# A change to a kernel

A Trainium2 kernel in raw Bass. Each change is traced through the code before it is run; then its result is given, and at the end why.

## The inputs

From the reference program:

~~~python
D_MODEL = 1024
BATCH = 1
SEQ = 512
DEPTH = 2
DEC_BATCH = 8
DEC_SEQ = 16
PAST_LEN = 256
CHUNK = 64
N_A = DEPTH // 2
N_B = DEPTH - N_A
HEAD_A = 64
H_A = D_MODEL // HEAD_A
LORA_DECAY = 64
LORA_AAA = 64
LORA_GATE = 128
HEAD_B = 64
H_B = D_MODEL // HEAD_B
D_B = H_B * HEAD_B
D_FF = -(-8 * D_MODEL // (3 * 256)) * 256
QBLK = 128
RMS_EPS = 1e-5
GN_EPS = 64e-5
SCALE = HEAD_B ** -0.5
F32 = jnp.float32
kernel_name = 'rwkv7_fox_yoco_stream_step'
_drawn_inputs = setup_inputs
def setup_inputs(seed: int = 0) -> dict:
    key = jax.random.key(seed)
    ks = iter(jax.random.split(key, 48))
    nrm = lambda shape, scale: scale * jax.random.normal(next(ks), shape, jnp.float32)
    uni = lambda shape, lo, hi: jax.random.uniform(next(ks), shape, jnp.float32, lo, hi)
    D = D_MODEL
    return {
        'x_prompt': nrm((BATCH, SEQ, D), 1.0),
        'x_sample': nrm((DEC_BATCH, DEC_SEQ, D), 1.0),
        'state_shift': nrm((N_A, DEC_BATCH, D), 1.0),
        'state_wkv': nrm((N_A, DEC_BATCH, H_A, HEAD_A, HEAD_A), 0.5),
        'cache_k': nrm((DEC_BATCH, PAST_LEN, H_B, HEAD_B), 1.0),
        'cache_v': nrm((DEC_BATCH, PAST_LEN, H_B, HEAD_B), 1.0),
        'cache_logf': jax.nn.log_sigmoid(uni((DEC_BATCH, PAST_LEN, H_B), 1.0, 4.0)),
        'ln1_g': 1.0 + nrm((DEPTH, D), 0.02),
        'ln2_g': 1.0 + nrm((DEPTH, D), 0.02),
        'w_gate': nrm((DEPTH, D, D_FF), D ** -0.5),
        'w_up': nrm((DEPTH, D, D_FF), D ** -0.5),
        'w_down': nrm((DEPTH, D_FF, D), D_FF ** -0.5),
        'mu': uni((N_A, 6, D), 0.0, 1.0),
        'w_r': nrm((N_A, D, D), D ** -0.5),
        'w_k': nrm((N_A, D, D), D ** -0.5),
        'w_v': nrm((N_A, D, D), D ** -0.5),
        'w_o': nrm((N_A, D, D), D ** -0.5),
        'w0': uni((N_A, D), -5.0, 1.0),
        'w1': nrm((N_A, D, LORA_DECAY), D ** -0.5),
        'w2': nrm((N_A, LORA_DECAY, D), 0.1 * LORA_DECAY ** -0.5),
        'a0': nrm((N_A, D), 0.5),
        'a1': nrm((N_A, D, LORA_AAA), D ** -0.5),
        'a2': nrm((N_A, LORA_AAA, D), 0.1 * LORA_AAA ** -0.5),
        'g1': nrm((N_A, D, LORA_GATE), D ** -0.5),
        'g2': nrm((N_A, LORA_GATE, D), LORA_GATE ** -0.5),
        'k_k': 0.85 + nrm((N_A, D), 0.02),
        'k_a': 1.0 + nrm((N_A, D), 0.02),
        'r_k': nrm((N_A, H_A, HEAD_A), 0.1),
        'lnx_g': 1.0 + nrm((N_A, D), 0.02),
        'lnx_b': nrm((N_A, D), 0.02),
        'kv_g': 1.0 + nrm((D,), 0.02),
        'w_kvf': nrm((D, 2 * D_B + H_B), D ** -0.5),
        'b_f': uni((H_B,), 1.0, 4.0),
        'w_q': nrm((N_B, D, D_B), D ** -0.5),
        'w_ob': nrm((N_B, D_B, D), D_B ** -0.5),
        'final_g': 1.0 + nrm((D,), 0.02),
    }
def setup_inputs(seed=0):
    import zlib
    import numpy as np
    out = dict(_drawn_inputs(seed))
    spreads = {}
    factors = {'ln2_g': 2.987,
     'w1': 8.0,
     'w2': 8.0,
     'k_k': 8.794,
     'k_a': 2.703,
     'lnx_g': 4.817,
     'lnx_b': 4.442,
     'kv_g': 2.771,
     'final_g': 8.655,
     'cache_k': 3.299,
     'cache_v': 2.954,
     'cache_logf': 8.0}
    for name, (base, spread) in spreads.items():
        noise = np.random.default_rng([zlib.crc32(name.encode()), seed]).standard_normal(out[name].shape)
        drawn = base * np.exp(spread * noise) if base else spread * noise
        out[name] = __import__('jax').numpy.asarray(drawn.astype(out[name].dtype))
    for name, factor in factors.items():
        out[name] = (out[name] * factor).astype(out[name].dtype)
    return out
~~~

## The kernel

This version passes the check below. Parts that the changes do not touch are left out, as marked.

~~~python
import numpy as np
D = 1024
P = 128
NF = D // P
TP = 512
NS = 8
TS = 16
T = TP + NS * TS
HALF = T // 2
NT = T // P
NPT = TP // P
HD = 64
NH = D // HD
PAST = 256
FFT = (12, 10)
CW = 256
# ... lines 17 to 33 left out
def tables():
# ... lines 35 to 42 left out
    same = row // TS == col // TS
# ... lines 44 to 47 left out
    half = np.arange(P // 2)[None, :]
# ... lines 49 to 51 left out
    keep = np.ones(T)
# ... lines 53 to 67 left out
def chunk_stream():
# ... lines 69 to 72 left out
    def ffn(layer):
        out, at = [], 0
# ... lines 75 to 84 left out
def build(nc, src, dst):
# ... lines 86 to 88 left out
    MUL, ADD, SUB, MAX = ALU.mult, ALU.add, ALU.subtract, ALU.max
# ... lines 90 to 94 left out
        def __call__(self, name, shape, dt=F32, rows=P):
# ... lines 96 to 174 left out
    assert rec.at <= rings_at
    slot_size = 4 * NF * CW
    def in_ring(part):
        return Space(rings_at + part, 229344)
    ring0 = in_ring(0)
    s_ar = ring0("s_ar", [2, 2, NS * TS])
    s_from = ring0("s_from", [2, 2, NS * TS], rows=HD)
    inv_n = ring0("inv_n", [NT, P])
    inv_t = in_ring(2 * slot_size - 4 * 2 * NT * P)("inv_t", [2, NT, 2, P])
    bk_tok = in_ring(4 * slot_size - 4 * 2 * NT * P)("bk_tok", [2, NT, 2, P])
    off = in_ring(4 * slot_size + 4 * 2 * NT * P)("off", [2, NT, HD])
    merge_tab = in_ring(4 * slot_size + 4 * 2 * NT * P + 4 * 2 * NT * HD)("merge_tab", [TABLE_W - MERGE_AT])
    packed = in_ring(4 * slot_size + 4 * 2 * NT * P + 4 * 2 * NT * HD + 4 * (TABLE_W - MERGE_AT))
    inv_f = packed("inv_f", [NT, 2, HD])
    gram_f = packed("gram_f", [2, NT, HD])
    key_t = Space(rkv_at, rkv_end)("key_t", [NF, T])
    query_t = Space(rkv_at + 4 * NF * T, rkv_end)("query_t", [NF, T])
    past = Space(rkv_end, arena_at)
# ... lines 193 to 198 stand in the diff
    log_l = Space(work_at + 12 * T, rings_at)("log_l", [T], rows=2 * NH)
    fox = Space(work_at, work_at + 4 * 6 * T)
    key_decay = fox("key_decay", [2, 2, TP])
    past_decay = fox("past_decay", [2, PAST + P])
    prob2 = fox("prob2", [2, TP])
    fox = Space(work_at + 4 * 6 * T, rings_at)
    logf = fox("logf", [T], rows=2 * NH)
    c_new = fox("c_new", [T], rows=2 * NH)
    s_mask = fox("s_mask", [NS, P])
# ... lines 208 to 216 stand in the diff
    ring5 = in_ring(5 * slot_size)
    prob_t = ring5("prob_t", [2, 2, TP])
# ... lines 219 to 225 stand in the diff
        if lo >= MERGE_AT:
            return merge_tab[0:rows, lo - MERGE_AT:hi - MERGE_AT]
        return table[0:rows, lo:hi]
    def col(name, k):
        n = VECTORS.index(name)
        return vec[:, n, k:k + 1]
    ident = tab("ident")
    def pair_of(bank, rows=P, n=HALF):
# ... lines 234 to 237 left out
    def S(name):
        if name not in semaphores:
            semaphores[name] = nc.alloc_semaphore(name)
        return semaphores[name]
# ... lines 242 to 260 left out
    def read(ins, key):
        ins.then_inc(bank_read[place[key][0]], 1)
    def emptied(eng, key):
        bank, n, _ = place[key]
        eng.wait_ge(bank_read[bank], n + 1)
# ... lines 266 to 275 left out
    C_R, C_L, C_K, C_V, C_O = (first_of[w] for w in ("w_r", "w_lora", "w_k", "w_v", "w_o"))
    C_KV, C_F, C_Q, C_OB = (first_of[w] for w in ("w_kv", "w_f", "w_q", "w_ob"))
# ... lines 278 to 378 left out
    UNITS = [u for g in range(NF)
             for u in (("p", g, 3), ("s", g, 0), ("p", g, 2), ("s", g, 1), ("p", g, 1), ("p", g, 0))]
    NU = len(UNITS)
    unit = {u: i for i, u in enumerate(UNITS)}
    LAST_SAMPLE = unit["s", NS - 1, 1]
    def unit_keys(i):
        kind, _, n = UNITS[i]
        return PAST + P if kind == "s" else (n + 1) * P
    def is_sample(i):
        return UNITS[i][0] == "s"
    def out_key(i):
        kind, a, n = UNITS[i]
# ... lines 391 to 410 left out
    class Chain:
        def __init__(self, eng, name):
            self.eng, self.sem, self.n = eng, S(name), 0
        def mark(self, ins):
            ins.then_inc(self.sem, 1)
# ... lines 416 to 421 left out
    def load_chunk(sp, c):
        w, i, n = stream[c]
        if c >= 2:
            sp.wait_ge(S("w_lo_made"), c - 1)
        sp.dma_start(raw[:, c % 2, 0:n], src[w][i]).then_inc(S(f"raw{c % 2}_in"), 16)
# ... lines 427 to 433 left out
    for l in (0, 1):
        for part, tiles in enumerate(FFT):
            for n in range(tiles):
                chunk_end[C_GU[l][part] + n] = filled_at("lin", C_GU[l][part] + n, 3)
            for mc in range(D // CW):
# ... lines 439 to 441 left out
    user_end = {"w": filled_at("low", 0), "a": filled_at("low", 1), "g": filled_at("low", 2),
                "r": chunk_end[C_L - 1], "k": chunk_end[C_V - 1], "v": chunk_end[C_O - 1], "o": chunk_end[C_O + 3],
                "ffn0": chunk_end[C_GU[0][1] + FFT[1] - 1], "kv": chunk_end[C_F], "q": chunk_end[C_OB - 1],
                "ob": chunk_end[C_OB + 3]}
    def wait_chunk_used(eng, c):
        eng.wait_ge(*chunk_end[c])
    def make_hi(act, c):
        n = stream[c][2]
        act.wait_ge(S(f"raw{c % 2}_in"), 16 * (c // 2 + 1))
# ... lines 451 to 453 left out
    def make_lo(dve, c):
        n = stream[c][2]
        dve.wait_ge(S("w_hi_made"), c + 1)
        dve.tensor_tensor(w_lo[:, c % 2, 0:n], raw[:, c % 2, 0:n], w_hi[:, c % 2, 0:n].bitcast(F32), SUB) \
           .then_inc(S("w_lo_made"), 1)
    def three(pe, out, w, wl, x, xl, start, stop):
        pe.matmul(out, w, x, start=start, stop=False)
        pe.matmul(out, w, xl, start=False, stop=False)
        return pe.matmul(out, wl, x, start=False, stop=stop)
    def chunk_views(c, tiles=NF, width=CW):
        n = tiles * width
        return (w_hi[:, c % 2, 0:n].rearrange("p (k n) -> p k n", k=tiles),
# ... lines 466 to 473 stand in the diff
        if c in FIRST_CHUNKS or LAST_CHUNKS.get(user) == c:
            pe_by_tiles(pe, c, user, 0, NF)
            return
        hi, lo = chunk_views(c)
        xh, xl = x_of(user)
        for q in range(4):
            mt, t0 = q // 2, q % 2 * HALF
            bank = claim(pe, ("lin", c, q))
# ... lines 482 to 484 left out
            fill(mm, ("lin", c, q))
    def pe_by_tiles(pe, c, user, k0, k1):
        last = LAST_CHUNKS.get(user) == c
        hi, lo = chunk_views(c)
        if k0 == 0:
            pe.wait_ge(S("w_lo_made"), c + 1)
            for q in range(4):
                claim(pe, ("lin", c, q))
        for k in range(k0, k1):
            wait_split(pe, user, k)
            for q in range(4):
                mt, t0 = q // 2, q % 2 * HALF
                mm = three(pe, ps[:, place[("lin", c, q)][0], 0:HALF], hi[:, k, mt * P:(mt + 1) * P],
                           lo[:, k, mt * P:(mt + 1) * P], x_of(user)[0][:, k, t0:t0 + HALF], x_of(user)[1][:, k, t0:t0 + HALF],
                           k == 0, k == NF - 1)
                if k == NF - 1:
                    fill(mm, ("lin", c, q))
                elif last and q == 3:
                    mm.then_inc(S("tile_released"), 1)
# ... lines 504 to 531 left out
    def pe_pair(pe, key, c, width, user, m0=0):
# ... lines 533 to 536 left out
        for k in range(NF):
# ... lines 538 to 542 left out
            if user in RELEASED and k < NF - 1:
                mm.then_inc(S("tile_released"), 1)
        fill(mm, key)
    def act_x_hi(act, user, k, source, source_made):
        act.wait_ge(*source_made)
        before = [u for u in USERS[:use[user]] if x_of(u)[0] is x_of(user)[0]]
        if before and before[-1] in RELEASED and k < NF - 1:
            act.wait_ge(S("tile_released"), (NF - 1) * RELEASED.index(before[-1]) + k + 1)
        elif before:
            act.wait_ge(*user_end[before[-1]])
        act.activation(x_of(user)[0][:, k, :], source, ACT.Copy).then_inc(S("x_hi_made"), 1)
    def dve_x_lo(dve, user, k, source):
        xh, xl = x_of(user)
        dve.wait_ge(S("x_hi_made"), 8 * use[user] + k + 1)
        dve.tensor_tensor(xl[:, k, :], source, xh[:, k, :].bitcast(F32), SUB).then_inc(S("x_lo_made"), 1)
# ... lines 558 to 561 left out
    def act_rms(act, j, chain, sq, inv, tmp):
        for k in range(NF):
            if j == 0:
                act.wait_ge(S(f"x{k // 2}_in"), 16)
# ... lines 566 to 663 left out
    def dve_ffn(dve, l, chain):
        for part, tiles in enumerate(FFT):
            for pair in range(tiles // 2):
# ... lines 667 to 669 left out
                for q in range(5):
# ... lines 671 to 676 left out
                        read(dve.tensor_tensor(e, ps[:, place[("lin", cg, q)][0], 0:HALF], e, MUL), ("lin", cg, q))
# ... lines 678 to 681 left out
                        read(dve.tensor_tensor(gate_h[:, q % 2, :], ps[:, bank, 0:HALF], e, MUL), ("lin", cg + 1, q))
                    if q:
# ... lines 684 to 687 left out
                        dve.tensor_tensor(hid_lo[:, j, t0:t0 + HALF], gate_h[:, p % 2, :],
                                          hid_hi[:, j, t0:t0 + HALF].bitcast(F32), SUB).then_inc(S("hid_lo_made"), 1)
# ... lines 690 to 709 left out
    def act_first(act, chain):
# ... lines 711 to 718 left out
        act.activation(shift_out[:, :, :], xn[:, :, TP:EXT:TS + 1], ACT.Copy).then_inc(S("shift_out_made"), 1)
# ... lines 720 to 765 left out
    def pool_first(pool, chain):
# ... lines 767 to 769 left out
        for k in range(NF):
            pool.wait_ge(S("normed"), k + 1)
            for prompt in (True, False):
                x = xn[:, k, :]
                ins = pool.tensor_tensor(plain(diff[:, k, :], prompt), tokens(x, prompt, 0), tokens(x, prompt, 1), SUB)
            ins.then_inc(S("differed"), 1)
# ... lines 776 to 779 left out
    def dve_first(dve, chain):
        dve_rms(dve, 0, chain, rms_inv0, rms_tmp0, squares0[:, 0, :])
        dve.wait_ge(S("vectors_in"), 16)
        for k in range(NF):
            for prompt in (True, False):
                ins = dve.scalar_tensor_tensor(tokens(xn[:, k, :], prompt, 1), plain(h[:, k, :], prompt),
                                               col("ln1_0", k), plain(rms_inv0[:, :], prompt), MUL, MUL)
            ins.then_inc(S("normed"), 1)
# ... lines 788 to 823 left out
    def dve_mixes(dve, mi, k0, k1):
        user, mu = MIXES[mi]
        for k in range(k0, k1 + 1):
            e = 8 * mi + k
            if k < k1:
# ... lines 829 to 831 left out
                for prompt in (True, False):
                    ins = dve.scalar_tensor_tensor(plain(mix_f[:, e % 2, :], prompt), plain(diff[:, k, :], prompt),
                                                   col(f"mu{mu}", k), tokens(xn[:, k, :], prompt, 1), MUL, ADD)
                ins.then_inc(S("mixed"), 1)
# ... lines 836 to 877 left out
    def score(f, hh, u, which):
# ... lines 879 to 916 left out
    def pe_grams(pe, f, u0, u1):
# ... lines 918 to 920 left out
        for u in range(u0, u1):
            at = slice(u * P, (u + 1) * P)
# ... lines 923 to 934 left out
    def pe_by_token(pe, f):
# ... lines 936 to 940 left out
        for j in range(3):
            bank = claim(pe, ("bk_tok", f, j))
            for n in range(2 * j, min(2 * j + 2, NT)):
                for q in range(2):
                    at = (n % 2 * 2 + q) * P
# ... lines 946 to 1135 left out
    def act_roots(act, f, done, chain):
# ... lines 1137 to 1145 left out
        if tile_of(f):
            act.activation(tmp_q[:, :], tmp_q[:, :], ACT.Exp, scale=-0.5, bias=tab("log_shift")).then_inc(S("kk_root"), 1)
    def act_seeds(act, f):
        act.activation(inv_t[:, f % 2, :, :, 0:P:2].rearrange("p u h c -> p (u h) c"),
                       ident[:, 0:P:2].unsqueeze(1).broadcast_to([P, 2 * NT, HD]), ACT.Copy).then_inc(S("inv_seeded"), 1)
# ... lines 1151 to 1213 left out
    def pool_rec(pool, i, chain):
        f = i - 1
        if tile_of(f):
            if f:
                filled(pool, ("s_from", f - 1))
            for hh in range(2):
                ins = pool.tensor_scalar(s_ar[:, hh, :, :], ra[:, f % 2, :, TP:T], tab("head")[:, hh:hh + 1], 1.0, MUL, MUL)
            ins.then_inc(S("s_ar_made"), 1)
# ... lines 1222 to 1231 left out
        for k in range(SLOTS):
            if tile_of(i + 1) and k < 12:
                pool_prepare(pool, i + 1, k, chain)
            if tile_of(i - 1) and k in (6, 11):
# ... lines 1236 to 1241 left out
                pool.tensor_tensor(spread[:, 1, :, :], v_of(f, SAMPLE, hh).unsqueeze(1).broadcast_to([P, NS, HD]),
                                   tab("stream").unsqueeze(2).broadcast_to([P, NS, HD]), MUL).then_inc(S("v_spread_made"), 1)
# ... lines 1244 to 1319 left out
    def dve_variance(dve, f):
        dve.wait_ge(S("y_squared"), f + 1)
        dve.tensor_reduce(stats[:, 1, :], r_t[:, f, :].rearrange("p (g i) -> p g i", i=HD), AX.X, ADD).then_inc(S("var_made"), 1)
    def dve_normed(dve, f):
        groups = k_t[:, f, :].rearrange("p (g i) -> p g i", i=HD)
        dve.wait_ge(S("std_made"), f + 1)
        dve.tensor_tensor(groups, groups, stats[:, 1, :].unsqueeze(2).broadcast_to([P, 2 * NT, HD]), MUL).then_inc(S("y_normed"), 1)
# ... lines 1327 to 1351 left out
    def dve_prepare(dve, f, k, chain):
        part = T // 4
        if 1 <= k <= 4:
            x = sig_w[:, (k - 1) * part:k * part]
            ins = dve.reciprocal(x, x)
# ... lines 1357 to 1362 left out
            chain(dve.tensor_tensor_scan(c_sum[:, :], tab("keep"), sig_w[:, :], 0.0, MUL, ADD))
# ... lines 1364 to 1367 left out
        elif k == 6:
# ... lines 1369 to 1373 left out
            dve.tensor_tensor(c_sum[:, :], c_mid[:, :], sig_w[:, :], SUB).then_inc(S("sums_made"), 1)
        elif 7 <= k <= 10:
            x = gate_a[:, (k - 7) * part:(k - 6) * part]
            ins = dve.reciprocal(x, x)
            if k == 10:
                ins.then_inc(S("gate_a_made"), 1)
# ... lines 1380 to 1418 left out
    def dve_states(dve, f, k, chain):
        for step, n in STEPS[k]:
# ... lines 1421 to 1430 left out
            elif step == "out":
# ... lines 1432 to 1434 left out
                for hh in range(2):
                    rows = slice(hh * HD, (hh + 1) * HD)
                    ins = dve.scalar_tensor_tensor(state_p[rows, hh, :], ps[rows, bank, rows], decays[rows, f % 3, n:n + 1],
# ... lines 1438 to 1446 left out
        if k in (8, 11):
# ... lines 1448 to 1454 left out
            dve.tensor_tensor(spread[:, 0, :, :], su_tok[:, hh, :].unsqueeze(1).broadcast_to([P, NS, HD]),
                              tab("stream").unsqueeze(2).broadcast_to([P, NS, HD]), MUL).then_inc(S("spread_made"), 1)
    def dve_centre(dve, f, chain):
# ... lines 1458 to 1463 left out
        dve.tensor_tensor(groups, groups, stats[:, 0, :].unsqueeze(2).broadcast_to([P, 2 * NT, HD]), SUB).then_inc(S("y_centred"), 1)
        emptied(dve, ("bonus", f))
        filled(dve, ("s_state", f))
        dve.tensor_tensor(s_v[:, :].rearrange("p (t h i) -> p t h i", t=NT, h=2),
                          v_tok[:, :, f * P:(f + 1) * P].rearrange("p t (h i) -> p t h i", h=2),
                          bonus[:, f % 3, :, :].unsqueeze(3).broadcast_to([P, NT, 2, HD]), MUL).then_inc(S("sv_made"), 1)
    def dve_output(dve, f, k):
        out_f = r_t[:, f, :]
        if k == 0:
# ... lines 1473 to 1477 left out
            read(dve.tensor_tensor(out_f, out_f, flat_pair(bank), ADD), ("sv_t", f))
# ... lines 1479 to 1482 left out
    def pe_fox(pe):
        pe_rms(pe, 2, squares)
        for c in range(C_KV, C_KV + 4):
            pe_features(pe, c, "kv")
        for c in range(C_KV + 4, C_KV + 8):
            pe_tokens(pe, c, "kv")
        pe_pair(pe, ("f",), C_F, P, "kv")
        for c in range(C_Q, C_Q + 4):
            pe_features(pe, c, "q")
        for i in range(NU + 4):
            if i < NU:
                pe_scores(pe, i)
            if 2 <= i < NU + 2:
                pe_prob_t(pe, i - 2)
            if 3 <= i < NU + 3:
                pe_out(pe, i - 3)
            j = o_t_at(i)
            if j is not None:
                key = ("o_t", j)
                emptied(pe, out_key(j))
                bank = claim(pe, key)
                fill(pe.transpose(ps[:, bank, 0:P], o_tok[:, UNITS[j][2], :], ident), key)
    def pe_scores(pe, i):
        kind, a, n = UNITS[i]
# ... lines 1507 to 1513 stand in the diff
                    mm = pe.matmul(ps[32 * f4:32 * f4 + 32, bank, keys], q_stream[:, a, f, :], of[:, f, :], start=True, stop=True)
        else:
            keys = (n + 1) * P
            for hh in range(2):
                rows = slice(hh * HD, (hh + 1) * HD)
                mm = pe.matmul(ps[:, bank + hh, 0:keys], query_t[rows, a, n * P:(n + 1) * P], key_t[rows, a, 0:keys], start=True, stop=True)
        fill(mm, ("score", i))
    def pe_prob_t(pe, i):
# ... lines 1522 to 1524 left out
        for hh in range(1 if is_sample(i) else 2):
# ... lines 1526 to 1528 left out
    def pe_out(pe, i):
        kind, a, n = UNITS[i]
        key = out_key(i)
        bank = claim(pe, key) if kind == "s" or n == NPT - 1 else place[key][0]
        emptied(pe, ("prob", i))
        if kind == "s":
            pe.wait_ge(S(f"past_v{a % 2}_in"), 16 * (a // 2 + 1))
            for b in range(3):
                for f4 in range(4):
                    f = 4 * n + f4
                    v = past_v[:, a % 2, b, f * P:(f + 1) * P] if b < 2 else v_tok[:, SAMPLE, f * P:(f + 1) * P]
# ... lines 1540 to 1547 left out
        if kind == "s" or n == 0:
# ... lines 1549 to 1551 left out
    def out_done(i):
        kind, a, n = UNITS[i]
        if kind == "s" or n == 0:
            return filled_at(*out_key(i))
        return S("pv_done"), (NPT - 1) * a + NPT - n
    def act_fox(act, chain):
        act_rms(act, 2, chain, squares, rms_inv, rms_tmp)
        act_norm_split(act, "kv")
# ... lines 1560 to 1566 left out
        act_norm_split(act, "q")
        for c in range(C_Q, C_Q + 4):
            if c + 1 < C_OB:
                make_hi(act, c + 1)
            act_feature_groups(act, c, c - C_Q, query_t, -HD ** -0.5)
            if c == C_Q:
                act.wait_ge(S("f_abs_made"), 1)
# ... lines 1574 to 1580 stand in the diff
                emptied(act, ("score", i))
                for hh in range(1 if is_sample(i) else 2):
                    ins = act.activation(probs[i % 3][:, hh, 0:n], probs[i % 3][:, hh, 0:n], ACT.Exp, scale=-1.0,
                                         bias=low[:, i % 3, hh:hh + 1], accum_out=row_sum[:, i % 3, hh:hh + 1])
                ins.then_inc(S("exp_made"), 1)
            if 2 <= i < NU + 2:
                j = i - 2
# ... lines 1588 to 1591 left out
                heads = 1 if is_sample(j) else 2
                read(act.activation(prob_t[:, j % 2, 0:heads, 0:n], ps[:, bank:bank + heads, 0:n], ACT.Copy), key)
            if i == 14:
                make_hi(act, C_OB)
            j = i - 3
            if 0 <= j < NU:
                kind, a, n = UNITS[j]
                if kind == "s":
# ... lines 1600 to 1602 left out
                    read(act.activation(o_tok[:, n, :], ps[:, bank, 0:P], ACT.Copy, scale=row_inv[:, j % 6, 0:1]), key)
                elif n == 0:
                    key = out_key(j)
                    bank = filled(act, key)
                    read(act.activation(query_t[:, a, 0:TP], ps[:, bank, :], ACT.Copy), key)
            j = o_t_at(i)
            if j is not None:
# ... lines 1610 to 1615 stand in the diff
                    ins = act.activation(query_t[rows, 4 * half:4 * half + 4, TP + s * TS:TP + (s + 1) * TS], v, ACT.Copy)
                read(ins, key)
        for f in range(NF):
            emptied(act, ("o_t", LAST_SAMPLE))
            act_x_hi(act, "ob", f, query_t[:, f, :], emptied_at("out_p", f))
    def dve_fox(dve, chain):
        dve_rms(dve, 2, chain, rms_inv, rms_tmp, squares[:, 0, :])
        dve_norm_split(dve, "kv", "kv_g")
# ... lines 1624 to 1627 left out
        read(dve.tensor_scalar(halves(logf[:, :]), pair_of(bank, 2 * NH), b_f[0:2 * NH, :], None, ADD), ("f",))
        dve_norm_split(dve, "q", "ln1_1")
        make_lo(dve, C_Q + 1)
        dve.wait_ge(S("x_scaled"), 8 * NORM_USERS.index("q") + NF)
        emptied(dve, ("f",))
        chain(dve.tensor_scalar(log_e[:, :], logf[:, :], -1.0, None, MUL))
        dve.tensor_tensor(log_e[:, :], log_e[:, :], logf[:, :], MAX).then_inc(S("f_abs_made"), 1)
        dve.wait_ge(S("f_exp_made"), 1)
        dve.tensor_scalar(log_u[:, :], log_e[:, :], 1.0, None, ADD).then_inc(S("f_u_made"), 1)
        dve.wait_ge(S("f_ln_made"), 1)
        chain(dve.tensor_scalar(log_u[:, :], log_u[:, :], -1.0, None, ADD))
        chain(dve.tensor_scalar(log_m[:, :], log_u[:, :], 0.0, None, ALU.is_equal))
        chain(dve.tensor_tensor(log_u[:, :], log_u[:, :], log_m[:, :], ADD))
        chain(dve.reciprocal(log_u[:, :], log_u[:, :]))
        chain(dve.tensor_tensor(log_l[:, :], log_l[:, :], log_e[:, :], MUL))
        chain(dve.tensor_tensor(log_l[:, :], log_l[:, :], log_u[:, :], MUL))
        chain(dve.tensor_tensor(log_m[:, :], log_m[:, :], log_e[:, :], MUL))
        chain(dve.tensor_tensor(log_l[:, :], log_l[:, :], log_m[:, :], ADD))
# ... lines 1646 to 1665 stand in the diff
                key, keys = ("score", i), unit_keys(i)
                bank = filled(dve, key)
# ... lines 1668 to 1673 stand in the diff
                                                   accum_out=low[:, i % 3, hh:hh + 1])
                read(ins, key)
            j = i - 1
            if j >= 0:
                keys = unit_keys(j)
                heads = 1 if is_sample(j) else 2
                dve.wait_ge(S("exp_made"), j + 1)
                ins = dve.reciprocal(row_inv[:, j % 6, 0:heads], row_sum[:, j % 3, 0:heads])
                if not is_sample(j):
                    chain(ins)
# ... lines 1684 to 1712 stand in the diff
                else:
                    emptied(pool, ("score", unit["p", a, n + 1]))
# ... lines 1715 to 1720 stand in the diff
            sp.dma_start(dst["state_p"][f, rows, :], state_p[rows, hh, :]).then_inc(S("state_p_stored"), 16)
    block = nc.Block()
    with block:
        @block.sync
        def _(sp):
            early = TABLE["ones"][1]
            sp.dma_start(table[:, 0:early], src["table"][:, 0:early]).then_inc(S("ones_in"), 16)
            for n in range(NF // 2):
                sp.dma_start(h[:, 2 * n:2 * n + 2, :], src["x"][:, 2 * n:2 * n + 2, :]).then_inc(S(f"x{n}_in"), 16)
            sp.dma_start(vec[:, :, :], src["vec"]).then_inc(S("vectors_in"), 16)
            sp.dma_start(shift_tab[:, :, :], src["shift"]).then_inc(S("shift_tab_in"), 16)
            load_chunk(sp, 0)
            sp.dma_start(b_f[0:2 * NH, :], src["b_f"]).then_inc(S("tables_in"), 16)
            sp.dma_start(table[:, early:], src["table"][:, early:MERGE_AT]).then_inc(S("tables_in"), 16)
            load_chunk(sp, 1)
            sp.wait_ge(S("shift_out_made"), 1)
            sp.dma_start(dst["shift"], shift_out[:, :, :]).then_inc(S("shift_stored"), 16)
            for c in range(2, C_O):
                load_chunk(sp, c)
            mixes_used(sp)
            for f in range(2):
                if f:
                    sp.wait_ge(S("low_wa2_in"), 16 * f)
                sp.dma_start(low_wa2[:, f, :], src["low_wa2"][f]).then_inc(S("low_wa2_in"), 16)
            sp.dma_start(state_s[:, :, :], src["state"][0]).then_inc(S("state_s_in"), 16)
            sp.wait_ge(*chunk_end[C_O - 1])
            sp.dma_start(merge_tab[:, :], src["table"][:, MERGE_AT:]).then_inc(S("merge_tab_in"), 16)
            for f in range(NF):
                if f + 2 < NF:
                    filled(sp, ("za", f))
                    sp.wait_ge(S("low_wa2_in"), 16 * (f + 2))
                    sp.dma_start(low_wa2[:, f % 2, :], src["low_wa2"][f + 2]).then_inc(S("low_wa2_in"), 16)
# ... lines 1753 to 1756 left out
                sp.dma_start(low_g2[:, f % 2, :], src["low_g2"][f]).then_inc(S("low_g2_in"), 16)
# ... lines 1758 to 1760 left out
                if f:
                    sp.wait_ge(S("state_s_made"), f)
                    sp.dma_start(dst["state_s"][f - 1], state_s[:, :, :]).then_inc(S("state_s_stored"), 16)
                    sp.wait_ge(S("state_s_stored"), 16 * f)
                    sp.dma_start(state_s[:, :, :], src["state"][f]).then_inc(S("state_s_in"), 16)
# ... lines 1766 to 1768 left out
            load_chunk(sp, C_O)
            filled(sp, ("bk_tok", NF - 1, 2))
            sp.dma_start(h[:, :, :], src["x"]).then_inc(S("x_again_in"), 16)
# ... lines 1772 to 1774 left out
            sp.dma_start(dst["state_s"][NF - 1], state_s[:, :, :]).then_inc(S("state_s_stored"), 16)
            filled(sp, ("y", NF - 1, NPT - 1))
            load_chunk(sp, C_O + 1)
            sp.wait_ge(S("state_p_stored"), 32 * NF)
            sp.wait_ge(S("state_s_stored"), 16 * NF)
            for c in range(C_O + 2, C_OB):
                load_chunk(sp, c)
                if c == C_Q:
                    for n in (C_KV + 3,):
                        for q in range(4):
                            emptied(sp, ("lin", n, q))
                    sp.dma_start(dst["k"], key_t[:, :, :]).then_inc(S("kv_stored"), 16)
                if c == C_Q + 1:
# ... lines 1788 to 1831 stand in the diff
            for k in range(NF):
                sp.wait_ge(S("y_made"), k + 1)
                sp.dma_start(dst["y"][:, k, :], h[:, k, :]).then_inc(S("y_stored"), 16)
            sp.wait_ge(S("y_stored"), 16 * NF)
            sp.wait_ge(S("kv_stored"), 32)
            sp.wait_ge(S("logf_stored"), 16)
# ... lines 1838 to 1886 left out
        def _(dve):
# ... lines 1888 to 1894 left out
            for c in range(C_O, C_O + 4):
                make_lo(dve, c + 1)
                for q in range(4):
                    add_to_h(dve, ("lin", c, q), None, 2 * (c - C_O) + q // 2, q % 2 * HALF)
# ... lines 1899 to 1902 left out
            for c in range(C_OB, C_OB + 4):
                make_lo(dve, c + 1)
                for q in range(4):
                    n = c - C_OB
                    add_to_h(dve, ("lin", c, q), ("down", 0, 1, n, q), 2 * n + q // 2, q % 2 * HALF)
# ... lines 1908 to 1914 left out
def pack_chunks(w, tiles=NF, width=CW):
    k, n = w.shape
    a = w.reshape(k // P // tiles, tiles, P, n // width, width).transpose(3, 0, 2, 1, 4)
    return np.ascontiguousarray(a.reshape(-1, P, tiles * width))
def pack_inputs(i):
    a = {n: np.asarray(v) for n, v in i.items()}
    out = {}
    x = np.concatenate([a["x_prompt"].reshape(TP, D), a["x_sample"].reshape(NS * TS, D)])
    out["x"] = np.ascontiguousarray(x.T.reshape(NF, P, T).transpose(1, 0, 2))
# ... lines 1924 to 1934 stand in the diff
            "kv_g": a["kv_g"], "final_g": a["final_g"], "lnx_g": a["lnx_g"][0], "lnx_b": a["lnx_b"][0]}
    for n in range(6):
        flat[f"mu{n}"] = a["mu"][0, n]
    out["vec"] = np.ascontiguousarray(np.stack([flat[n].reshape(NF, P) for n in VECTORS]).transpose(2, 0, 1))
    out["low_wa2"] = np.ascontiguousarray(np.concatenate([a["w2"][0], a["a2"][0]]).reshape(P, NF, P).transpose(1, 0, 2))
    out["low_g2"] = np.ascontiguousarray(a["g2"][0].reshape(P, NF, P).transpose(1, 0, 2))
    out["w_lora"] = pack_chunks(np.concatenate([a["w1"][0], a["a1"][0], a["g1"][0]], 1))
    for n in ("w_r", "w_k", "w_v", "w_o", "w_q", "w_ob"):
        out[n] = pack_chunks(a[n][0])
    out["w_kv"] = pack_chunks(a["w_kvf"][:, :2 * D])
    out["w_f"] = pack_chunks(np.concatenate([a["w_kvf"][:, 2 * D:]] * (P // NH), 1), width=P)
# ... lines 1946 to 1951 left out
    out["s_mask"] = sample_mask().reshape(P, NS, P)
    return out
OUTPUTS = {"y": (P, NF, T), "shift": (P, NF, NS + 1), "state_p": (NF, P, HD), "state_s": (NF, P, NS, HD),
           "k": (P, NF, T), "v": (P, NT, D), "logf": (NH, T)}
def unpack_outputs(o):
    def rows(a):
        return a.transpose(2, 1, 0).reshape(a.shape[2], D)
    y, k = rows(o["y"]), rows(o["k"])
    v = o["v"].transpose(1, 0, 2).reshape(T, D)
    shift = rows(o["shift"])
    lf = o["logf"].T
# ... lines 1963 to 1970 left out
def kernel(**inputs):
# ... lines 1972 to 1976 left out
    arrays, src, dst = {}, {}, {}
    for name, a in packed.items():
        arrays[f"in_{name}"] = a
        src[name] = nc.dram_tensor(f"in_{name}", a.shape, mybir.dt.from_np(a.dtype), kind="ExternalInput").ap()
    for name, shape in OUTPUTS.items():
        dst[name] = nc.dram_tensor(f"out_{name}", shape, mybir.dt.float32, kind="ExternalOutput").ap()
# ... lines 1983 to 1985 left out
~~~

## The check

Each version is built for the chip and then run in the instruction-level simulator with its race detector on. The run must end, and the outputs must be finite and agree with the reference within bounds. A version can fail by a data race, a semaphore race, a deadlock, NaN or inf, wrong values, a read of memory that it has not written, or a refusal by the build. The simulator fills memory that was never written with NaN and refuses most reads of bytes that still belong to an earlier tile.

## Change 1, to the kernel above

~~~diff
--- before.py
+++ after.py
@@ -193,6 +193,8 @@
     past_k = past("past_k", [2, NF, PAST])
     past_v = past("past_v", [2, PAST // P, D])
     o_tok = past("o_tok", [2, P])
+    past_log = past("past_log", [2, 2, PAST])
+    new_rows = past("new_rows", [2, P])
     log_e = Space(work_at, rings_at)("log_e", [T], rows=2 * NH)
     log_m = Space(work_at + 4 * T, rings_at)("log_m", [T], rows=2 * NH)
     log_u = Space(work_at + 8 * T, rings_at)("log_u", [T], rows=2 * NH)
@@ -208,9 +210,7 @@
     low = fox("low", [3, 2])
     row_sum = fox("row_sum", [3, 2])
     row_inv = fox("row_inv", [6, 2])
-    log_past = in_ring(0)("log_past", [NS, PAST], rows=2 * NH)
     q_stream = in_ring(slot_size)("q_stream", [NS, NF, 2 * TS])
-    c_past = in_ring(2 * slot_size)("c_past", [NS, PAST], rows=2 * NH)
     ring3 = in_ring(3 * slot_size)
     prob0 = ring3("prob0", [2, TP])
     prob1 = ring3("prob1", [2, TP])
@@ -219,7 +219,6 @@
     probs = (prob0, prob1, prob2)
     decay_prompt = nc.dram_tensor("decay_prompt", (NH, TP), F32, kind="Internal").ap()
     decay_rows = nc.dram_tensor("decay_rows", (NH * TS, P), F32, kind="Internal").ap()
-    decay_past = nc.dram_tensor("decay_past", (NH * TS, NS, PAST), F32, kind="Internal").ap()
     ps = nc.alloc_psum_tensor("ps", [P, 8, 512], F32)
     def tab(name, rows=P):
         lo, hi = TABLE[name]
@@ -466,8 +465,8 @@
                 w_lo[:, c % 2, 0:n].rearrange("p (k n) -> p k n", k=tiles))
     def wait_split(pe, user, k):
         pe.wait_ge(S("x_lo_made"), 8 * use[user] + k + 1)
-    RELEASED = ("r", "w", "a", "k", "kv")
-    LAST_CHUNKS = {"r": C_L - 1, "k": C_V - 1}
+    RELEASED = ("r", "w", "a", "k", "kv", "q")
+    LAST_CHUNKS = {"r": C_L - 1, "k": C_V - 1, "q": C_OB - 1}
     FIRST_CHUNKS = (C_R, C_K, C_V, C_O, C_GU[0][0], C_KV, C_Q, C_OB, C_GU[1][0])
     def pe_features(pe, c, user):
         pe.wait_ge(S("w_lo_made"), c + 1)
@@ -1507,7 +1506,7 @@
         bank = claim(pe, ("score", i))
         if kind == "s":
             pe.wait_ge(S(f"past_k{a % 2}_in"), 16 * (a // 2 + 1))
-            pe.wait_ge(S("q_stream_made"), 1)
+            pe.wait_ge(S("q_stream_made"), a + 1)
             for keys, of in ((slice(0, PAST), past_k[:, a % 2, :, :]), (slice(PAST, PAST + P), key_t[:, :, TP:T])):
                 for f4 in range(4):
                     f = 4 * n + f4
@@ -1574,7 +1573,6 @@
                 act.activation(log_e[:, :], log_e[:, :], ACT.Exp, scale=-1.0).then_inc(S("f_exp_made"), 1)
                 act.wait_ge(S("f_u_made"), 1)
                 act.activation(log_l[:, :], log_u[:, :], ACT.Ln).then_inc(S("f_ln_made"), 1)
-        act.wait_ge(S("q_stream_made"), 1)
         for i in range(NU + 5):
             if i < NU:
                 n = unit_keys(i)
@@ -1610,6 +1608,7 @@
                 _, s, half = UNITS[j]
                 key = ("o_t", j)
                 bank = filled(act, key)
+                act.wait_ge(S("q_stream_made"), s + 1)
                 for pp in range(2):
                     rows = slice(pp * HD, (pp + 1) * HD)
                     v = ps[rows, bank, 0:P].rearrange("p (f c) -> p f c", f=4)[:, :, pp * TS:(pp + 1) * TS]
@@ -1646,20 +1645,16 @@
         chain(dve.tensor_scalar(logf[:, :], logf[:, :], 0.0, None, ALU.min))
         dve.tensor_tensor(logf[:, :], logf[:, :], log_l[:, :], SUB).then_inc(S("logf_made"), 1)
         dve.wait_ge(S("logf_made"), 1)
+        def one(n):
+            return tab("ones", 2 * NH)[:, 0:1].broadcast_to([2 * NH, n])
+        dve.tensor_tensor_scan(c_new[:, 0:TP], one(TP), logf[:, 0:TP], 0.0, MUL, ADD)
+        dve.tensor_tensor_scan(c_new[:, TP:T], tab("keep", 2 * NH)[:, TP:T], logf[:, TP:T], 0.0, MUL, ADD).then_inc(S("decay_made"), 1)
         for c in range(C_Q + 2, C_OB):
             make_lo(dve, c)
-        dve.wait_ge(*user_end["q"])
-        def one(n):
-            return tab("ones", 2 * NH)[:, 0:1].broadcast_to([2 * NH, n])
-        dve.wait_ge(S("log_past_in"), 16)
-        dve.tensor_tensor_scan(c_new[:, 0:TP], one(TP), logf[:, 0:TP], 0.0, MUL, ADD)
-        for s in range(NS):
-            ins = dve.tensor_tensor_scan(c_past[:, s, :], one(PAST), log_past[:, s, :], 0.0, MUL, ADD)
-        chain(ins)
-        for s in range(NS):
-            at = slice(TP + s * TS, TP + (s + 1) * TS)
-            ins = dve.tensor_tensor_scan(c_new[:, at], one(TS), logf[:, at], c_past[:, s, PAST - 1:PAST], MUL, ADD)
-        ins.then_inc(S("decay_made"), 1)
+        def scan_past(s, half):
+            dve.wait_ge(S(f"past_log{s % 2}_in"), 16 * (s // 2 + 1))
+            dve.tensor_tensor_scan(past_decay[:, half, 1:PAST], tab("ones")[:, 0:1].broadcast_to([P, PAST - 1]),
+                                   past_log[:, s % 2, half, 0:PAST - 1], 0.0, MUL, SUB).then_inc(S("past_scanned"), 1)
         for i in range(NU + 1):
             if i < NU:
                 kind, a, n = UNITS[i]
@@ -1668,6 +1663,8 @@
                 if i >= 3:
                     filled(dve, ("prob", i - 3))
                 dve.wait_ge(S("decay_masked"), i + 1)
+                if kind == "s":
+                    dve.wait_ge(S("past_scanned"), 2 * a + n + 1)
                 for hh in range(1 if kind == "s" else 2):
                     decay = past_decay[:, n, :] if kind == "s" else key_decay[:, a % 2, hh, 0:keys]
                     ins = dve.tensor_tensor_reduce(probs[i % 3][:, hh, 0:keys], ps[:, bank + hh, 0:keys], decay, 1.0, 3e38, ADD, ALU.min,
@@ -1684,29 +1681,36 @@
                     for hh in range(2):
                         ins = dve.tensor_scalar(probs[j % 3][:, hh, 0:keys], probs[j % 3][:, hh, 0:keys], row_inv[:, j % 6, hh:hh + 1], None, MUL)
                 ins.then_inc(S("prob_made"), 1)
+            if i + 1 < NU and is_sample(i + 1):
+                scan_past(*UNITS[i + 1][1:])
             if i == 16:
                 make_lo(dve, C_OB)
         for f in range(NF):
             dve_x_lo(dve, "ob", f, query_t[:, f, :])
     def pool_fox(pool, chain):
         pool.wait_ge(S("logf_made"), 1)
-        for q in range(4):
-            emptied(pool, ("lin", C_OB - 1, q))
+        pool.memset(past_decay[:, :, 0:1], 0.0)
         pool.wait_ge(S("w_lo_made"), C_OB)
         chain(pool.memset(q_stream[:, :, :, :], 0.0))
-        for pp in range(2):
-            rows = slice(pp * HD, (pp + 1) * HD)
-            ins = pool.tensor_copy(q_stream[rows, :, :, pp * TS:(pp + 1) * TS],
-                                   query_t[rows, :, TP:T].rearrange("p f (s t) -> p s f t", s=NS))
-        ins.then_inc(S("q_stream_made"), 1)
-        pool.wait_ge(S("q_stream_made"), 1)
-        pool.wait_ge(S("s_mask_in"), 16)
+        def stream_queries(s):
+            for pp in range(2):
+                rows = slice(pp * HD, (pp + 1) * HD)
+                ins = pool.tensor_copy(q_stream[rows, s, :, pp * TS:(pp + 1) * TS], query_t[rows, :, TP + s * TS:TP + (s + 1) * TS])
+            ins.then_inc(S("q_stream_made"), 1)
+            pool.wait_ge(S("q_stream_made"), s + 1)
         for i in range(NU):
             kind, a, n = UNITS[i]
             if kind == "s":
-                pool.wait_ge(S(f"past_decay{n}_in"), 32 * (a + 1))
-                new = past_decay[:, n, PAST:]
-                ins = pool.tensor_tensor(new, new, s_mask[:, a, :], ADD)
+                if i == 1:
+                    pool.wait_ge(S("s_mask_in"), 16)
+                    pool.wait_ge(S("new_rows_in"), 16)
+                    for q in range(4):
+                        emptied(pool, ("lin", C_OB - 1, q))
+                    pool.wait_ge(S("decay_masked"), 1)
+                    stream_queries(0)
+                if a:
+                    emptied(pool, ("score", unit["s", a - 1, n]))
+                ins = pool.tensor_tensor(past_decay[:, n, PAST:], new_rows[:, n, :], s_mask[:, a, :], ADD)
             else:
                 if n == NPT - 1:
                     pool.wait_ge(S(f"key_decay{a % 2}_in"), 16 * (a // 2 + 1))
@@ -1715,6 +1719,9 @@
                 last = key_decay[:, a % 2, :, n * P:(n + 1) * P]
                 ins = pool.tensor_tensor(last, last, tab("causal").unsqueeze(1).broadcast_to([P, 2, P]), ADD)
             ins.then_inc(S("decay_masked"), 1)
+            if kind == "s" and n == 1 and a + 1 < NS:
+                pool.wait_ge(S("decay_masked"), i + 1)
+                stream_queries(a + 1)
     def store_state_p(sp, f):
         for hh in range(2):
             rows = slice(hh * HD, (hh + 1) * HD)
@@ -1788,44 +1795,41 @@
                     for q in range(3):
                         emptied(sp, ("lin", C_F - 1, q))
                     sp.dma_start(dst["v"], v_tok[:, :, :]).then_inc(S("kv_stored"), 16)
-            sp.wait_ge(*user_end["q"])
-            sp.dma_start(log_past[:, :, :], src["past_logf"]).then_inc(S("log_past_in"), 16)
+            sp.wait_ge(S("decay_made"), 1)
+            sp.dma_start(decay_prompt, c_new[0:NH, 0:TP]).then_inc(S("decay_prompt_stored"), 16)
+            sp.dma_start(decay_rows.rearrange("(h q) n -> h q n", q=TS), c_new[0:NH, TP:T].unsqueeze(1).broadcast_to([NH, TS, P])) \
+              .then_inc(S("decay_stored"), 16)
+            sp.dma_start(s_mask[:, :, :], src["s_mask"]).then_inc(S("s_mask_in"), 16)
+            sp.dma_start(dst["logf"], logf[0:NH, :]).then_inc(S("logf_stored"), 16)
+            def load_key_decay(g):
+                sp.dma_start(key_decay[:, g % 2, :, :], decay_prompt[2 * g:2 * g + 2, :].unsqueeze(0).broadcast_to([P, 2, TP])) \
+                  .then_inc(S(f"key_decay{g % 2}_in"), 16)
             def load_past(s):
                 if s >= 2:
                     filled(sp, ("score", unit["s", s - 2, 1]))
                 sp.dma_start(past_k[:, s % 2, :, :], src["past_k"][s]).then_inc(S(f"past_k{s % 2}_in"), 16)
+                if s == 0:
+                    sp.wait_ge(*user_end["q"])
+                if s >= 2:
+                    sp.wait_ge(S("past_scanned"), 2 * s - 2)
+                sp.dma_start(past_log[:, s % 2, :, :], src["past_logf"][s]).then_inc(S(f"past_log{s % 2}_in"), 16)
+                if s == 0:
+                    sp.wait_ge(S("decay_stored"), 16)
+                    sp.dma_start(new_rows[:, :, :], decay_rows.rearrange("(b p) n -> p b n", p=P)).then_inc(S("new_rows_in"), 16)
                 if s >= 2:
                     sp.wait_ge(*out_done(unit["s", s - 2, 1]))
                 sp.dma_start(past_v[:, s % 2, :, :], src["past_v"][s]).then_inc(S(f"past_v{s % 2}_in"), 16)
-            sp.wait_ge(S("decay_made"), 1)
-            sp.dma_start(decay_prompt, c_new[0:NH, 0:TP]).then_inc(S("decay_prompt_stored"), 16)
-            sp.dma_start(decay_rows.rearrange("(h q) n -> h q n", q=TS), c_new[0:NH, TP:T].unsqueeze(1).broadcast_to([NH, TS, P]))               .then_inc(S("decay_stored"), 16)
-            for streams in (slice(0, 2), slice(2, NS)):
-                past_rows = c_past[0:NH, streams, :].rearrange("h s n -> h (s n)")
-                sp.dma_start(decay_past[:, streams, :].rearrange("(h q) s n -> h q (s n)", q=TS),
-                             past_rows.unsqueeze(1).broadcast_to([NH, TS, past_rows.shape[1]])).then_inc(S("decay_stored"), 16)
+            sp.wait_ge(S("decay_prompt_stored"), 16)
+            load_key_decay(0)
+            sp.wait_ge(S("tile_released"), (NF - 1) * RELEASED.index("q") + 4)
             load_past(0)
-            sp.dma_start(s_mask[:, :, :], src["s_mask"]).then_inc(S("s_mask_in"), 16)
-            sp.wait_ge(S("decay_prompt_stored"), 16)
-            for g in range(NF):
-                if g >= 2:
-                    emptied(sp, ("score", unit["p", g - 2, 0]))
-                sp.dma_start(key_decay[:, g % 2, :, :], decay_prompt[2 * g:2 * g + 2, :].unsqueeze(0).broadcast_to([P, 2, TP]))                   .then_inc(S(f"key_decay{g % 2}_in"), 16)
-                if g == 0:
-                    sp.wait_ge(S("decay_stored"), 48)
-                for half in range(2):
-                    heads = slice(half * P, (half + 1) * P)
-                    if g:
-                        emptied(sp, ("score", unit["s", g - 1, half]))
-                        sp.wait_ge(S(f"past_decay{half}_in"), 32 * g)
-                    sp.dma_start(past_decay[:, half, 0:PAST], decay_past[heads, g, :]).then_inc(S(f"past_decay{half}_in"), 16)
-                    sp.dma_start(past_decay[:, half, PAST:], decay_rows[heads, :]).then_inc(S(f"past_decay{half}_in"), 16)
-                if g + 1 < NS:
-                    load_past(g + 1)
-                if g == 0:
-                    sp.wait_ge(S("logf_made"), 1)
-                    sp.dma_start(dst["logf"], logf[0:NH, :]).then_inc(S("logf_stored"), 16)
-                    load_chunk(sp, C_OB)
+            load_key_decay(1)
+            load_past(1)
+            load_chunk(sp, C_OB)
+            for g in range(2, NF):
+                load_past(g)
+                emptied(sp, ("score", unit["p", g - 2, 0]))
+                load_key_decay(g)
             filled(sp, ("score", LAST_SAMPLE))
             for c in range(C_OB + 1, len(stream)):
                 load_chunk(sp, c)
@@ -1924,11 +1928,11 @@
     out["shift"] = np.ascontiguousarray(a["state_shift"][0].T.reshape(NF, P, NS).transpose(1, 0, 2))
     s = a["state_wkv"][0].reshape(NS, NF, 2, HD, HD).transpose(1, 2, 4, 0, 3)
     out["state"] = np.ascontiguousarray(s.reshape(NF, P, NS, HD))
-    k = a["cache_k"].reshape(NS, PAST, NF, P).transpose(0, 3, 2, 1)
+    k = a["cache_k"][:, ::-1].reshape(NS, PAST, NF, P).transpose(0, 3, 2, 1)
     out["past_k"] = np.ascontiguousarray(k)
-    out["past_v"] = np.ascontiguousarray(a["cache_v"].reshape(NS, PAST // P, P, D).transpose(0, 2, 1, 3))
-    lf = a["cache_logf"].transpose(2, 0, 1)
-    out["past_logf"] = np.ascontiguousarray(np.concatenate([lf, lf]))
+    out["past_v"] = np.ascontiguousarray(a["cache_v"][:, ::-1].reshape(NS, PAST // P, P, D).transpose(0, 2, 1, 3))
+    lf = a["cache_logf"][:, ::-1].reshape(NS, PAST, 2, NH // 2).transpose(0, 3, 2, 1)
+    out["past_logf"] = np.ascontiguousarray(np.repeat(lf, TS, 1))
     out["b_f"] = np.ascontiguousarray(np.concatenate([a["b_f"], a["b_f"]])[:, None])
     flat = {"ln1_0": a["ln1_g"][0], "ln1_1": a["ln1_g"][1], "ln2_0": a["ln2_g"][0], "ln2_1": a["ln2_g"][1],
             "w0": a["w0"][0], "a0": a["a0"][0], "k_k": a["k_k"][0], "k_a": a["k_a"][0], "r_k": a["r_k"][0].reshape(D),
~~~

### Trace

1. Hunks in diff order.
- Space `past` gains `past_log` [2,2,256] (4096 B) and `new_rows` [2,128] (1024 B).
- `log_past`, `c_past` and DRAM `decay_past` go.
- `RELEASED` and `LAST_CHUNKS` gain "q": `tile_released` and PE order in chunk C_OB-1.
- `pe_scores` waits `q_stream_made` a+1; ACT loses its early wait and gains one before it overwrites `query_t` sample columns.
- DVE: `c_new` scans move up and use `keep`; the `user_end["q"]` wait goes; `scan_past` makes `past_decay`.
- Pool: a memset of column 0, per-stream `stream_queries`, and new-key decay from `new_rows + s_mask`.
- SP: reordered stores and loads, early `past_k[0]`.
- Host: reversed past k, v, logf; `past_logf` is now [NS,128,2,256].

2. Mathematics. Queries carry `-HD ** -0.5` and the exponential has `scale=-1.0`, so the decay added is c_key minus a row constant. Taking c=0 at the end of the past, a past key has c equal to minus the sum of newer logf. With time reversed, column 0 is 0 and column j is minus the sum of `past_log[0..j-1]`. The scan over 1:256 reads 0:255, 255 elements each, with initial 0.0 and `MUL, SUB`, as required. New keys get their own per-stream cumulative sum, consistent with that zero.

3. Host layout. `lf` is [8,256,2,8] transposed to [8,8,2,256], then repeated 16 on axis 1 to [8,128,2,256]. Partition = 16*(head%8)+q, half = head//8. PE writes partitions 32*f4 + pp*16 + t for f=4n+f4, so head 8n+2*f4+pp sits at 16*(2*f4+pp)+t: equal. `decay_rows` as "(b p) n -> p b n" gives row 128b+p, the same split. K and V are both reversed before their reshape, so columns 0..255 and the two V blocks agree.

4. Does `tab("keep")[:, TP:T]` restart at each stream? The lines that fill `keep` are left out; it starts as ones and is used in the recurrence scan of `c_sum` with `MUL, ADD`, where zeros restart. Its place matters too: if its column were at or above `MERGE_AT`, it would be in `merge_tab`, in ring bytes later reused by weights. TABLE is left out, so this stays an unseen risk, not a finding. The first stream needs no zero, its initial being 0.0.

5. Scans of `c_new`. `logf_made` is waited on by DVE itself before the read. `decay_made` is on the second scan only; the Trainium skill calls VectorE's queue strict FIFO, so the first scan is finished as well. SP waits `decay_made` 1 before both stores.

6. `tile_released`. Each listed user adds 7; before "q" the total is 35. C_OB-1 now takes `pe_by_tiles`; k=0..6 with q==3 add to 42, and k=7 fills. SP waits 7*5+4=39, meaning tiles 0..3 are no longer read. `past_k[0]` is 8*256*4=8192 B and four tiles of 640 floats are 10240 B. That covers it if the split starts at `rkv_end`; the split's address is left out. For "ob", `act_x_hi` waits 36+k for k<7 if it shares q's buffer, else unchanged; both come after q's last chunk anyway. Four banks are claimed up front, as C_V-1 does; their earlier readers depend on no later matmul, so no cycle appears.

7. Space. `past` totals 16384+16384+1024+4096+1024=38912 B; the bounds `rkv_end` and `arena_at` are unprinted, so no sum can be compared. `past_log[0]`, `new_rows` and `past_k[1]` are all issued after `user_end["q"]`, so the split is dead by then.

8. Work area, used earlier than before. `key_decay` is 0..8192, `past_decay` 8192..11264, `prob2` up to 15360. `log_e/m/u/l` cover 0..10240. Their last read is the SUB with `logf_made`; Pool waits that before the memset at 8192 and 9728, SP reaches `key_decay(0)` through `decay_made`. `s_mask` and `c_new` lie beyond 15360 and are written before q's matmuls end. DVE has by then passed the x_lo split of q and `x_scaled`, so normalization readers are done. An operand of PE there is not visible.

9. `scan_past`. End of i=0: s=0, half 0, waits `past_log0_in` 16, inc to 1. End of i=2: half 1, inc 2. Middle s=3: units 19 and 21, incs 7 and 8, and the reader waits 2*3+n+1=7, 8. Last s=7: 15, 16. WAR on `past_decay[:, n, 1:256]`: its previous reader is DVE's own reduce six units earlier, and DVE has since waited `exp_made` for that unit, which ACT increments only after `emptied` of its score. Reload of slot 0 for s=2 waits `past_scanned` 2, both scans of stream 0; s=7 waits 12, both of stream 5. Slot semaphores reach 16*(s//2+1) with one load in flight.

10. Column 0. The Pool memset precedes the first `decay_masked`; each Q7 core is in order and completion needs all cores, so the DVE wait `decay_masked` covers it. Columns 256:384: Pool writes after `emptied` of the same half in stream a-1, and DVE reads after `decay_masked`. `new_rows` is read after `new_rows_in` 16, whose DMA follows `decay_stored` 16, now the only store on that semaphore.

11. `q_stream`. The memset waits `w_lo_made` C_OB, so raw slot 1 is finished, and `chain` waits for it. `stream_queries(0)` waits all four `lin` banks of C_OB-1 read, so ACT's `query_t` writes are complete. Two copies on 64 partitions each share one increment; could the first still run? An instruction completes only when all cores answer, and each core is FIFO, so no. Stream a+1 is copied after unit (s,a,1); PE waits a+1. ACT overwrites stream s only after s+1; other streams' columns are disjoint.

12. Removed waits. Without `user_end["q"]`, does DVE overwrite `w_hi` slot 1 through `prob0` early? It first waits for score 0, which PE issues after every q matmul. ACT's `prob_t` likewise follows PE's transposes. Slot 0 and slot 2 lost their tenants, so C_OB's raw and w_hi are freer than before.

13. Deadlock. SP: `key_decay(0)`, past 0, `key_decay(1)`, past 1, C_OB, then g=2. `load_past(2)` needs score 3, scans 2, output of unit 3 (PE trip 6); units 0..6 need only slots already loaded. `key_decay(2)` waits unit 5 read and serves unit 12. For g=7: outputs of unit 33 (trip 36) need group 6 at most, loaded one trip earlier. C_OB is loaded before ACT's i==14. Pool's i=1 waits need nothing later on SP. No cycle closes.

14. Operands. Pool touches SBUF only; the scan's inputs both start at partition 0; the one-column broadcast was already used. `logf_stored` still reaches 16.

15. Weighing. No printed line yields a fault. The riskiest new access is the early `past_k[0]` load over q's split, closed by the wait for 39 on `tile_released`; the place of `keep` and the capacity of `past` remain unseen. The forecast is that the version passes.

Verdict before the run: it passes the check (chance of passing: 75 in 100).

### Result

The version passed the check. It also gave the right result on a Trainium2 chip.

## Why change 1 passed

A near version failed with a data race:

~~~text
RaceCondition: Serialization hazard (Pool instruction with Q7 core 4 reading SBUF partitions 64-79 then Pool instruction with Q7 core 0 reading SBUF partitions 64-79): the earlier instruction is Pool instruction #137 and engine Pool is only synchronized with Pool instructions through #136 when the current instruction issues; two Q7 cores both reading, or both writing, the same 16 SBUF partitions at the same time can corrupt data and hang the Pool engine (seen on trn2 hardware). Make the Pool engine wait for the earlier instruction's completion before it issues the current one.
Earlier instruction:
[cut]
~~~

From that version to this one:

~~~diff
--- before.py
+++ after.py
@@ -1707,4 +1707,5 @@
                     for q in range(4):
                         emptied(pool, ("lin", C_OB - 1, q))
+                    pool.wait_ge(S("decay_masked"), 1)
                     stream_queries(0)
                 if a:
~~~

Easiest to break was the Pool query copy at `i == 1`. Unit 0's masking add, `pool.tensor_tensor(last, last, tab("causal")...)`, spans 128 partitions, so Q7 core 4 reads partitions 64-79. In `stream_queries(0)` the `pp = 1` copy starts at partition 64, so core 0 reads 64-79.

Program order does not order those two cores. The GPSIMD page of the Trainium skill states that consecutive Pool instructions are no barrier between cores. Counting cores from the operand's start, and the hazard of two reads, come from the message, which puts core 0 on partitions 64-79.

The passing version has `pool.wait_ge(S("decay_masked"), 1)`. Unit 0's add makes that increment on completion. The near version differs by that line alone and failed on exactly core 4 then core 0 on 64-79. The earlier instruction, #137, is likely that add and the later one the `pp = 1` copy; the message's text is cut before it names them.

Later streams are kept by `pool.wait_ge(S("decay_masked"), i + 1)`: unit 3 gives wait 4 before stream 1. In the other direction, `pool.wait_ge(S("q_stream_made"), s + 1)` holds the next 128-partition add. The two copies of one call use cores 0-3 on different partitions.

The trace in hindsight. The deciding place was only half treated: step 11 ordered the two copies against each other and against ACT, but never asked what unit 0's add was still reading, nor quoted the wait on `decay_masked` for 1. Step 15 ranked the early `past_k[0]` load as riskiest instead. Its wait recounts as 7*5+4 = 39, and the slot and scan counts of steps 9 and 13 hold too. Steps 4, 6 and 7 rested partly on left-out lines: the zeros of `keep`, the split's address, the bounds of `past`. Step 11's "raw slot 1 is finished" also needs a chunk parity that is not printed. The pass and the chip's right result settle these for this version.

To carry over. When a change puts a Pool instruction that starts at partition 64 behind one that spans 128 partitions, count the Q7 cores from each operand's start, and look for a wait on the earlier instruction's completion wherever different cores touch the same 16 partitions.
